# A change to a kernel

A Trainium2 kernel in raw Bass for eight cores. Each change is traced through the code before it is run; then its result is given, and at the end why.

## The inputs

From the reference program:

~~~python
D_MODEL = 1024
BATCH = 16
SEQ = 256
DEPTH = 2
DEC_BATCH = 4
DEC_SEQ = 1024
PAST_LEN = 512
GRID_W = 64
HEAD_DIM = 64
N_Q_HEADS = D_MODEL // 128
N_KV_HEADS = 2
GROUP = N_Q_HEADS // N_KV_HEADS
WINDOW = 128
ATTN_BLOCK = 128
ROPE_THETA = 10000.0
ROPE_AXIS_DIM = HEAD_DIM // 2
LRU_WIDTH = D_MODEL // 2
LRU_BLOCKS = 8
LRU_BLOCK_DIM = LRU_WIDTH // LRU_BLOCKS
LRU_CONV = 4
LRU_C = 8.0
CONF_WIDTH = D_MODEL // 2
CONF_CONV = 31
N_BRANCH = 3
BRANCH_WIDTH = D_MODEL // 2
Q_WIDTH = N_Q_HEADS * HEAD_DIM
KV_WIDTH = N_KV_HEADS * HEAD_DIM
IN_WIDTH = Q_WIDTH + 2 * KV_WIDTH + LRU_WIDTH + 2 * CONF_WIDTH
IN_SPLITS = (Q_WIDTH, Q_WIDTH + KV_WIDTH, Q_WIDTH + 2 * KV_WIDTH, Q_WIDTH + 2 * KV_WIDTH + LRU_WIDTH)
D_FF = 2816
FFN_CONV = 3
N_MOD = 6
ALPHA = (2 * DEPTH) ** 0.25
BETA = (8 * DEPTH) ** -0.25
LN_EPS = 1e-5
NEG_INF = -1e30
def setup_inputs(seed: int = 0) -> dict:
    key = jax.random.key(seed)
    ks = iter(jax.random.split(key, 48))
    f32 = jnp.float32
    def nrm(shape, scale):
        return jax.random.normal(next(ks), shape, f32) * scale
    u = jax.random.uniform(next(ks), (DEPTH, 2, LRU_WIDTH), f32, 0.9, 0.999)
    a_base = u ** (1.0 / LRU_C)
    lru_lambda = jnp.log(a_base) - jnp.log1p(-a_base)
    D = D_MODEL
    return {
        'x_prompt': nrm((BATCH, SEQ, D), 1.0),
        'x_sample': nrm((DEC_BATCH, DEC_SEQ, D), 1.0),
        'cache_k': nrm((DEC_BATCH, DEPTH, PAST_LEN, N_KV_HEADS, HEAD_DIM), 1.0),
        'cache_v': nrm((DEC_BATCH, DEPTH, PAST_LEN, N_KV_HEADS, HEAD_DIM), 1.0),
        'state_lru': nrm((DEC_BATCH, DEPTH, 2, LRU_WIDTH), 0.5),
        'c': nrm((DEC_BATCH, D), 1.0),
        'c_ctx': nrm((D,), 1.0),
        'w_mod': nrm((DEPTH, D, N_MOD * D), 0.5 * D ** -0.5),
        'b_mod': nrm((DEPTH, N_MOD * D), 0.01),
        'w_in': nrm((DEPTH, D, IN_WIDTH), D ** -0.5),
        'attn_sink': nrm((DEPTH, N_Q_HEADS), 1.0),
        'lru_conv_w': nrm((DEPTH, LRU_CONV, LRU_WIDTH), LRU_CONV ** -0.5),
        'lru_conv_b': nrm((DEPTH, LRU_WIDTH), 0.02),
        'lru_wa': nrm((DEPTH, 2, LRU_BLOCKS, LRU_BLOCK_DIM, LRU_BLOCK_DIM), LRU_BLOCK_DIM ** -0.5),
        'lru_ba': nrm((DEPTH, 2, LRU_WIDTH), 0.02),
        'lru_wx': nrm((DEPTH, 2, LRU_BLOCKS, LRU_BLOCK_DIM, LRU_BLOCK_DIM), LRU_BLOCK_DIM ** -0.5),
        'lru_bx': nrm((DEPTH, 2, LRU_WIDTH), 0.02),
        'lru_lambda': lru_lambda,
        'conf_dw_w': nrm((DEPTH, CONF_CONV, CONF_WIDTH), CONF_CONV ** -0.5),
        'conf_dw_b': nrm((DEPTH, CONF_WIDTH), 0.02),
        'conf_ln_g': 1.0 + nrm((DEPTH, CONF_WIDTH), 0.02),
        'conf_ln_b': nrm((DEPTH, CONF_WIDTH), 0.02),
        'w_branch': nrm((DEPTH, N_BRANCH, BRANCH_WIDTH, D), BRANCH_WIDTH ** -0.5),
        'w_merge': nrm((DEPTH, D, N_BRANCH * D), D ** -0.5),
        'b_merge': nrm((DEPTH, N_BRANCH * D), 0.02),
        'w_out': nrm((DEPTH, D, D), BETA * D ** -0.5),
        'ln1_g': 1.0 + nrm((DEPTH, D), 0.02),
        'ln1_b': nrm((DEPTH, D), 0.02),
        'ffn_w_up': nrm((DEPTH, D, 2 * D_FF), D ** -0.5),
        'ffn_conv_w': nrm((DEPTH, FFN_CONV, 2 * D_FF), FFN_CONV ** -0.5),
        'ffn_conv_b': nrm((DEPTH, 2 * D_FF), 0.02),
        'ffn_w_down': nrm((DEPTH, D_FF, D), BETA * D_FF ** -0.5),
        'ln2_g': 1.0 + nrm((DEPTH, D), 0.02),
        'ln2_b': nrm((DEPTH, D), 0.02),
    }
~~~

## The kernel

This version passes the check below. Parts that the changes do not touch are left out, as marked.

~~~python
from contextlib import ExitStack
import itertools
import numpy as np
import concourse.bass as bass
import concourse.mybir as mybir
from concourse.bass_utils import run_bass_kernel_spmd
F32 = mybir.dt.float32
BF16 = mybir.dt.bfloat16
AF = mybir.ActivationFunctionType
ALU = mybir.AluOpType
D = 1024
T = 1024
DEPTH = 2
# ... lines 14 to 21 left out
NSLOT = 4
# ... lines 23 to 34 left out
WIN_CHUNKS = ["kA", "v", "q0", "q1", "q2", "q3", "xb0", "xb1", "xb2", "xb3",
# ... lines 36 to 53 left out
def weight_tiles():
    names = []
    for l in range(DEPTH):
        if l == 0:
            names += [(("mod", 0, j), 8, 512) for j in range(4)]
        names += [(("win", l, j), 8, WIN_TILES[j][1]) for j in range(3)]
        names += [(("mod", l, j), 8, 512) for j in range(4, 12)]
        names += [(("win", l, 3), 8, 512), (("win", l, 4), 8, 512)]
        for n in range(8):
            names += [(("mg", l, n), 24, 128), (("br", l, n), 12, 128)]
            if l + 1 < DEPTH and 2 <= n < 6:
                names += [(("mod", l + 1, n - 2), 8, 512)]
# ... lines 66 to 69 left out
    for name, kc, ncols in names:
        own = name[0] != "mod" and name[:2] != ("win", 0)
# ... lines 72 to 91 left out
        self.ins = ins
    def then_inc(self, sig, event):
        sig.mark(event)
        if self.ins is not None:
            self.ins.then_inc(sig.sem, sig.step)
# ... lines 97 to 100 left out
    def wait_ge(self, sig, event):
        if self.e is None:
            return
        v = sig.value[event]
        if self.seen.get(sig, 0) < v:
            self.e.wait_ge(sig.sem, v)
            self.seen[sig] = v
    def matmul(self, out, lhsT, rhs, start, stop):
        return Ins(self.e and self.e.matmul(out, lhsT, rhs, start=start, stop=stop))
    def transpose(self, out, in_, identity):
        return Ins(self.e and self.e.transpose(out=out, in_=in_, identity=identity))
    def activation(self, out, in_, func, **kw):
        return Ins(self.e and self.e.activation(out=out, in_=in_, func=func, **kw))
# ... lines 114 to 121 left out
    def tensor_copy(self, out, in_):
        return Ins(self.e and self.e.tensor_copy(out=out, in_=in_))
# ... lines 124 to 131 left out
class Banks:
    def __init__(self):
        self.of = {}
# ... lines 135 to 138 left out
    def turn(self):
        b = self.i % 7
        self.i += 1
        return b
# ... lines 143 to 146 left out
    def turn8(self):
        b = self.i % 8
        self.i += 1
        return b
    def take(self, group, b):
        before = self.held.get(b)
        self.held[b] = group
        self.of[group] = b
        return before
def build_program():
# ... lines 157 to 173 left out
    ident_d = din("ident", [128, 128])
# ... lines 175 to 184 left out
    xT = sb("xT", [128, 8, T], F32)
    hT = sb("hT", [128, 8, T], BF16)
    wsl = sb("wsl", [128, NSLOT, SLOT_ELEMS], BF16)
    ident = sb("ident", [128, 128], F32)
# ... lines 189 to 196 left out
    modT = sb("modT", [128, DEPTH, 48], F32)
    der = sb("der", [128, 32], F32)
# ... lines 199 to 211 left out
    attnT = sb("attnT", [128, 4, T], BF16)
    lruT = sb("lruT", [128, 4, T], BF16)
# ... lines 214 to 225 left out
    psum = es.enter_context(nc.psum_tensor("ps", [128, 8, 512], F32))
# ... lines 227 to 234 left out
    def af32(off, shape):
        n = int(np.prod(shape[1:]))
        return shaped(arena[0:shape[0], off // 4:off // 4 + n], shape[1:])
    def abf(off, shape):
        n = int(np.prod(shape[1:]))
        return shaped(arena_b[0:shape[0], off // 2:off // 2 + n], shape[1:])
    def halves(ap):
        return ap.rearrange("p (s t) -> p s t", s=2)
    def by_flag(ap):
        return bass.broadcast_tensor_aps(ap, flag[:, 0:1].rearrange("p (a b) -> p a b", a=1))
    def segs(ap):
        return ap.rearrange("p (s t) -> p s t", s=NSEG)
    def tsl(th):
        return slice(th * 512, (th + 1) * 512)
    def V(l, name, col=0, n=1):
        o = _VOFF[name] + col
        return vecs[:, l, o:o + n]
    XIN = [af32(i * 4096, [128, 1024]) for i in range(8)]
    qT = abf(0, [128, 4, T])
    kT = abf(8192, [128, 2, T])
    ckT = abf(12288, [128, 2, 512])
    NPT = 6
    pt = [abf(16384 + i * 2048, [128, 2, 512]) for i in range(NPT)]
    kraw = af32(16384, [128, T])
    vraw = af32(20480, [128, T])
    vaug = abf(28672, [128, 4, 8, 128])
    cvaug = abf(36864, [128, 4, 4, 128])
    ktok = af32(40960, [128, 8, 128])
    vtok = af32(45056, [128, 8, 128])
    ckf = af32(49152, [128, 4, 128])
    cksf = af32(51200, [128, 4, 128])
    rsh = (af32(14336, [128, 512]), af32(55296, [128, 512]))
    rt1 = (af32(53248, [128, 512]), af32(57344, [128, 512]))
    rd = af32(57344, [128, 512])
    ob = af32(59392, [128, 512])
    xl = [af32(i * 4096, [128, T]) for i in range(2)]
    xlb = abf(8192, [128, T])
    w4 = [abf(10240, [128, 32, 32]), confT2[:, 2 * NSEG * UPP:2 * NSEG * UPP + 1024].rearrange("p (a b) -> p a b", a=32)]
    Ib = [[af32(12288 + (2 * i + d) * 4096, [128, T]) for d in range(2)] for i in range(2)]
    Ab = [af32(28672 + d * 4096, [128, T]) for d in range(2)]
    Sb = [af32(36864 + d * 4096, [128, T]) for d in range(2)]
    cvo = af32(45056, [128, 4, T])
    mergeT = abf(0, [128, 8, T])
    s01 = af32(16384, [128, 2, 2, 512])
    s2 = af32(24576, [128, 4, 512])
    m01 = af32(32768, [128, 4, 512])
    mtmp = af32(40960, [128, 2, 512])
    gtail = abf(0, [128, 2, T])
    gl = abf(4096, [128, 2, T])
    gt_ = af32(8192, [128, 2, T])
    dnw = abf(16384, [128, 4, NFF, 128])
    vt = af32(53248, [128, 2, T])
    taps = (gt_, vt)
    cmean, crstd, csq, ccv = af32(4096, [128, T]), af32(8192, [128, T]), abf(0, [128, 2, T]), abf(12288, [128, 2, T])
    mean2 = af32(38912, [128, 2, 512])
    rstd2 = af32(43008, [128, 2, 512])
    sq2 = abf(47104, [128, 3, 512])
    cv2 = abf(50176, [128, 3, 512])
    YT = [af32(o, [128, 1024]) for o in (4096, 8192, 12288, 53248, 57344, 16384, 20480, 24576)]
    def gTc(c):
        if c < 4:
            return lruT[:, c, :]
        if c < 8:
            return confT[:, c - 4, :]
        if c < 12:
            return attnT[:, c - 8, :]
# ... lines 301 to 306 left out
    wpos = {tile[0]: i for i, tile in enumerate(wtiles)}
    def slot_view(s, kc, ncols):
        return wsl[:, s, 0:kc * ncols].rearrange("p (k n) -> p k n", k=kc)
    def weight_source(kind, l, j, kc, ncols, off):
        if kind == "mod":
# ... lines 312 to 317 left out
    def wview(name):
        i = wpos[name]
        return slot_view(i % NSLOT, *wtiles[i][1:3])
# ... lines 321 to 324 left out
    ld = {n: sig("ld_" + n, 16) for n in ("ident", "vecs", "cond", "flag", "h0", "ropec", "ropes", "mask", "lruw", "stk")}
    xin_in = [sig("xin%d" % i, 16) for i in range(8)]
    w_in = [sig("w_in%d" % i, 16) for i in range(NSLOT)]
# ... lines 328 to 334 left out
    grp = sig("grp")
    pv_done = sig("pv_done")
    ln_sum = sig("ln_sum")
    by_act = sig("by_act")
    by_dve = sig("by_dve")
# ... lines 340 to 343 left out
    h_ok = sig("h_ok")
# ... lines 345 to 382 left out
    banks = Banks()
# ... lines 384 to 386 left out
    def PG(group):
        return psum[:, banks.of[group], :]
    def PG2(group):
        b = banks.of[group]
# ... lines 391 to 396 left out
    for c in range(4):
        for th in range(2):
            tl = [("ctx", kc, 0, 0) for kc in range(4)] + [("band",) + bt for bt in band_tiles(th)]
            for ti, t_ in enumerate(tl):
                att_tiles.append((c, th, ti, len(tl), t_))
# ... lines 402 to 407 left out
    def pe_bank(pe, group, b):
        before = banks.take(group, b)
        if before in by_act.value:
            pe.wait_ge(by_act, before)
        if before in by_dve.value:
            pe.wait_ge(by_dve, before)
        return PB(b)
    def pe_pair_at(pe, group, b0):
        for b in (b0, b0 + 1):
            before = banks.held.get(b)
            if before in by_act.value:
                pe.wait_ge(by_act, before)
            if before in by_dve.value:
                pe.wait_ge(by_dve, before)
            banks.held[b] = group
        banks.of[group] = b0
        return psum[:, b0:b0 + 2, :]
    def pe_weights(pe, name):
        i = wpos[name]
        pe.wait_ge(w_in[i % NSLOT], i)
        return wview(name)
    def pe_mod(pe, l, j, n4s=range(4)):
        wv = pe_weights(pe, ("mod", l, j))
        pe.wait_ge(scond_ok, 0)
        if n4s[0] == 0 and j == 0:
            pe_bank(pe, ("mod", l, "A"), MODB)
        elif n4s[0] == 0 and j == 4:
            pe_bank(pe, ("mod", l, "B"), MODB)
        ps = PB(MODB)
# ... lines 437 to 441 left out
        if n4s[-1] == 3:
            ins.then_inc(grp, ("mod", l, j))
            w_end[wpos[("mod", l, j)]] = ("mod", l, j)
    def pe_win(pe, l, cname, ths=(0, 1), turn=banks.turn):
        col = WIN_CHUNKS.index(cname) * 128
        j = [i for i, (c0, n_) in enumerate(WIN_TILES) if c0 <= col < c0 + n_][0]
        off = col - WIN_TILES[j][0]
        wv = pe_weights(pe, ("win", l, j))
        for th in ths:
            ps = pe_bank(pe, ("win", l, cname, th), turn())
            for kc in range(8):
                pe.wait_ge(h_ok, (l, 0, kc, th))
# ... lines 454 to 462 stand in the diff
                pe.wait_ge(by_act, ("win", l, "kA" if name == "k" else "v", th))
                ps = pe_bank(pe, ("tok", l, name, th), banks.turn8())
                for q in range(4):
                    blk = th * 4 + q
                    ins = pe.transpose(ps[:, q * 128:(q + 1) * 128], raw[:, blk * 128:(blk + 1) * 128], ident[:])
                ins.then_inc(grp, ("tok", l, name, th))
        for vi, (sig_, src) in enumerate(((ck_in, ckf), (cks_in, cksf))):
            pe.wait_ge(sig_, l)
            ps = pe_bank(pe, ("ck", l, vi), banks.turn8())
            for kc in range(4):
                ins = pe.transpose(ps[:, kc * 128:(kc + 1) * 128], src[:, kc, :], ident[:])
            ins.then_inc(grp, ("ck", l, vi))
    def pe_scores(pe, l, gi):
        c, th, ti, ntl, (kind, kb, jl, jh) = att_tiles[gi]
        g = c // 2
        pe.wait_ge(rot_ok, (l, "q%d" % c, th))
        ps = pe_pair_at(pe, ("S", l, gi), 2 * (gi % 2))
        ver = [0 if e_ == g else 1 for e_ in range(2)]
        own = [slice(64 * e_, 64 * e_ + 64) for e_ in range(2)]
        if kind == "ctx":
            pe.wait_ge(by_act, ("ck", l, 1))
            for e_ in range(2):
                ins = pe.matmul(ps[:, e_, :], ckT[own[e_], ver[e_], kb * 128:(kb + 1) * 128], qT[own[e_], c, tsl(th)],
                                start=True, stop=True)
        else:
            pe.wait_ge(rot_ok, (l, "kA", 1))
            pe.wait_ge(ld["mask"], 0)
# ... lines 490 to 497 left out
    def pe_values(pe, l, gi):
        c, th, ti, ntl, (kind, kb, jl, jh) = att_tiles[gi]
# ... lines 500 to 508 left out
        for e_ in range(2):
            group = ("O", l, c, th, e_)
            if ti == 0:
                pe_bank(pe, group, 4 + (2 * (c * 2 + th) + e_) % 3)
            vv = cvaug[:, g * 2 + e_, kb, :] if kind == "ctx" else vaug[:, g * 2 + e_, kb, :]
            ins = pe.matmul(PG(group)[:, q0:q1], vv, pt[gi % NPT][:, e_, 0:q1 - q0], start=(ti == 0), stop=(ti == ntl - 1))
            ins.then_inc(pv_done, (l, gi, e_))
    def pe_attn(pe, l):
        for gi in range(NT + LAG):
# ... lines 518 to 522 left out
            if gi == NT:
                banks.i = 0
# ... lines 525 to 527 left out
    def pe_pair(pe, group):
        return pe_pair_at(pe, group, 2 * banks.turn4())
    def pe_local_conv(pe, l, c):
        ps = pe_pair(pe, ("lc", l, c))
# ... lines 532 to 534 left out
        for th in range(2):
# ... lines 536 to 539 left out
    def pe_gates(pe, l, c):
        pe.wait_ge(ld["lruw"], l)
        pe.wait_ge(xlb_ok if c else xl_ok, (l, c))
        for d, gt in GATES:
            ps = pe_pair(pe, ("gt", l, c, d, gt))
            for th in range(2):
                ins = pe.matmul(ps[:, th, :], lruw[:, (d * 2 + gt) * 4 + c, :], xlb[:, tsl(th)], start=True, stop=True)
            ins.then_inc(grp, ("gt", l, c, d, gt))
    def pe_glu_in(pe, l, c):
        j = 3 + c // 2
        wv = pe_weights(pe, ("win", l, j))
        for i, name in enumerate(("a", "g")):
            off = (c % 2) * 256 + i * 128
            ps = pe_pair(pe, (name, l, c))
            for th in range(2):
                for kc in range(8):
                    ins = pe.matmul(ps[:, th, :], wv[:, kc, off:off + 128], hT[:, kc, tsl(th)], start=(kc == 0), stop=(kc == 7))
            ins.then_inc(grp, (name, l, c))
        w_end[wpos[("win", l, j)]] = ("g", l, c)
# ... lines 559 to 566 left out
        for th in range(2):
# ... lines 568 to 580 left out
    def pe_conf_sums(pe, l, c):
        if c == 0:
            for q in range(4):
                pe_bank(pe, ("cln", l, q), q)
# ... lines 585 to 587 left out
        for th in range(2):
            pe.matmul(PG(("cln", l, th)), onesb[:, :], ccv[:, c % 2, tsl(th)], start=(c == 0), stop=(c == 3))
            ins = pe.matmul(PG(("cln", l, 2 + th)), onesb[:, :], csq[:, c % 2, tsl(th)], start=(c == 0), stop=(c == 3))
        ins.then_inc(ln_sum, (l, "c", c))
    def pe_gate_in(pe, l, it, bank):
        n, th = it // 2, it % 2
        wg = pe_weights(pe, ("mg", l, n))
        for b in range(3):
            ps = pe_bank(pe, ("G", l, it, b), bank())
            for kc in range(8):
                ins = pe.matmul(ps, wg[:, b * 8 + kc, :], hT[:, kc, tsl(th)], start=(kc == 0), stop=(kc == 7))
            ins.then_inc(grp, ("G", l, it, b))
        w_end[wpos[("mg", l, n)]] = ("G", l, n * 2 + 1, 2)
    def pe_branch(pe, l, it, b, bank):
        n, th = it // 2, it % 2
# ... lines 603 to 609 left out
        src = (attnT, lruT, confT)[b]
        ps = pe_bank(pe, ("P", l, it, b), bank())
        for kc in range(4):
            ins = pe.matmul(ps, wb[:, 4 * b + kc, :], src[:, kc, tsl(th)], start=(kc == 0), stop=(kc == 3))
        ins.then_inc(grp, ("P", l, it, b))
        w_end[wpos[("br", l, n)]] = ("P", l, n * 2 + 1, 2)
    def pe_merge(pe, l):
# ... lines 617 to 633 left out
        pe_bank(pe, ("fin", l), 4)
        pe.transpose(PB(4)[0:32, 0:128], fin[:, :], ident[:]).then_inc(grp, ("fin", l))
        banks.i = 0
        for it in range(4):
            pe_branch(pe, l, it, 2, banks.turn)
        for it in range(4, 16):
            pe_gate_in(pe, l, it, banks.turn)
            for b in range(3):
                pe_branch(pe, l, it, b, banks.turn)
            if l + 1 < DEPTH and it % 2 == 1 and it < 12:
                pe_mod(pe, l + 1, (it - 5) // 2)
    def pe_sums(pe, l, tag, th, n):
        idx = th * 8 + n
        if n == 0:
            for q in range(2):
                pe_bank(pe, ("ln", l, tag, th, q), 4 + 2 * th + q)
        pe.wait_ge(consts, "ones")
        pe.wait_ge(ln_act, (l, tag, "copy", idx))
        pe.matmul(PG(("ln", l, tag, th, 0)), onesb[:, :], cv2[:, idx % 3, :], start=(n == 0), stop=(n == 7))
        pe.matmul(PG(("ln", l, tag, th, 1)), onesb[:, :], sq2[:, idx % 3, :], start=(n == 0),
                  stop=(n == 7)).then_inc(ln_sum, (l, tag, idx))
    def pe_out(pe, l):
        for idx in range(16 + LN_LAG):
            if idx < 16:
                th, n = idx // 8, idx % 8
                wv = pe_weights(pe, ("out", l, n // 4))
                pe.wait_ge(by_dve, ("P", l, 14 + th, 2))
                ps = pe_bank(pe, ("out", l, n, th), idx % 4)
                for kc in range(8):
                    ins = pe.matmul(ps, wv[:, kc, (n % 4) * 128:(n % 4 + 1) * 128], mergeT[:, kc, tsl(th)],
                                    start=(kc == 0), stop=(kc == 7))
                ins.then_inc(grp, ("out", l, n, th))
                w_end[wpos[("out", l, n // 4)]] = ("out", l, n, 1)
            if idx >= LN_LAG:
                pe_sums(pe, l, "1", (idx - LN_LAG) // 8, (idx - LN_LAG) % 8)
    def pe_up(pe, l, i, hv, th):
# ... lines 670 to 673 left out
        ps = PG2(group)
        co = hv * 256 + (i % 2) * 128
        for kc in range(8):
            pe.wait_ge(h_ok, (l, 1, kc, th))
            ins = pe.matmul(ps[:, th, :], wv[:, kc, co:co + 128], hT[:, kc, tsl(th)], start=(kc == 0), stop=(kc == 7))
        if th == 1:
            ins.then_inc(grp, group)
            w_end[wpos[("up", l, i // 2)]] = group
    def pe_ffn(pe, l):
        for th in range(2):
# ... lines 684 to 690 left out
        banks.i = 0
    def pe_dn_part(pe, l, th, n, k0, k1):
# ... lines 693 to 698 left out
        if k0 == 0:
            pe_bank(pe, group, (th * 8 + n) % 4)
        for kc in range(k0, k1):
            pe.wait_ge(gate_ok, (l, kc))
            ins = pe.matmul(PG(group), wv[:, kc, :], gTc(kc)[:, tsl(th)], start=(kc == 0), stop=(kc == NFF - 1))
        if k1 == NFF:
            ins.then_inc(grp, group)
            if n >= 4:
                w_end[wpos[("dn", l, n)]] = group
    def pe_yt(pe, tb, b0):
        for half in range(2):
            pe.wait_ge(xn_ok, (DEPTH - 1, "2", 7, tb // 4))
            ps = pe_bank(pe, ("yt", tb, half), b0 + half)
            for q in range(4):
                ins = pe.transpose(ps[:, q * 128:(q + 1) * 128], xT[:, half * 4 + q, tb * 128:(tb + 1) * 128], ident[:])
            ins.then_inc(grp, ("yt", tb, half))
    def pe_dn(pe, l):
        for n in range(3):
            pe_dn_part(pe, l, 0, n, 0, NFF - 2)
        for idx in range(16 + LN_LAG):
            if idx < 3:
                pe_dn_part(pe, l, 0, idx, NFF - 2, NFF)
            elif idx < 16:
                pe_dn_part(pe, l, idx // 8, idx % 8, 0, NFF)
            if idx >= LN_LAG:
                pe_sums(pe, l, "2", (idx - LN_LAG) // 8, (idx - LN_LAG) % 8)
            if l == DEPTH - 1 and idx in YT_AT:
                for tb in YT_AT[idx]:
# ... lines 727 to 741 stand in the diff
                    pe_mod(pe, 0, j)
            pe_attn_in(pe, l)
            pe_attn(pe, l)
            pe_lru(pe, l)
            pe_merge(pe, l)
            pe_out(pe, l)
            pe_ffn(pe, l)
            pe_dn(pe, l)
        for tb in range(4, 8):
            pe_yt(pe, tb, 2 * (tb % 2))
    def act_squares(act, l, tag, kind, th, n):
        idx = th * 8 + n
        act.wait_ge(by_dve, (kind, l, n, th))
        if idx >= 3:
            act.wait_ge(ln_sum, (l, tag, idx - 3))
        act.activation(sq2[:, idx % 3, :], xT[:, n, tsl(th)], AF.Square).then_inc(ln_act, (l, tag, "sq", idx))
        act.activation(cv2[:, idx % 3, :], xT[:, n, tsl(th)], AF.Copy).then_inc(ln_act, (l, tag, "copy", idx))
    def act_mean(act, l, tag, th):
        ps = PG(("ln", l, tag, th, 0))
        act.wait_ge(ln_sum, (l, tag, th * 8 + 7))
        act.activation(rstd2[:, th, :], ps, AF.Square, scale=1.0 / D).then_inc(ln_act, (l, tag, "msq", th))
        act.activation(mean2[:, th, :], ps, AF.Copy, scale=1.0 / D).then_inc(by_act, ("ln", l, tag, th, 0))
    def act_rstd(act, l, tag, th):
# ... lines 765 to 767 left out
        act.activation(rstd2[:, th, :], rstd2[:, th, :], AF.Exp, scale=-0.5).then_inc(ln_act, (l, tag, "rstd", th))
    def act_h(act, l, tag, th, c):
        act.wait_ge(ln_dve, (l, tag, "z", th, c))
        z = xT[:, c, tsl(th)]
        if tag == "2" and l + 1 == DEPTH:
            act.activation(z, z, AF.Identity, bias=V(l, "l2b", c, 1), scale=V(l, "l2g", c, 1)).then_inc(xn_ok, (l, tag, c, th))
# ... lines 774 to 776 left out
        act.activation(hT[:, c, tsl(th)], z, AF.Identity, bias=gb[:, part, 1, c:c + 1],
                       scale=gb[:, part, 0, c:c + 1]).then_inc(h_ok, (l if part else l + 1, part, c, th))
    def act_x(act, l, tag, c):
        act.wait_ge(h_ok, (l, 1, c, 1) if tag == "1" else (l + 1, 0, c, 1))
        g, b_ = ("l1g", "l1b") if tag == "1" else ("l2g", "l2b")
        act.activation(xT[:, c, :], xT[:, c, :], AF.Identity, bias=V(l, b_, c, 1), scale=V(l, g, c, 1)).then_inc(xn_ok, (l, tag, c))
    def act_yt(act, tb):
        act.wait_ge(grp, ("yt", tb, 0))
        act.activation(YT[tb][:, 0:512], PG(("yt", tb, 0)), AF.Copy).then_inc(by_act, ("yt", tb, 0))
# ... lines 786 to 799 left out
                for tb in YT_AT.get(n + 8, ()):
                    act_yt(act, tb)
        act_mean(act, l, tag, 1)
        act_rstd(act, l, tag, 1)
        for c in range(8):
            act_h(act, l, tag, 1, c)
    def act_prepare(act):
        for l in range(DEPTH):
            act.activation(derl[:, l, 8:16], V(l, "llam", 0, 8), AF.Exp, scale=-1.0).then_inc(pre_act, (l, "exp"))
            act.activation(esink[:, l, :], V(l, "sink", 0, 8), AF.Exp).then_inc(pre_act, (l, "sink"))
# ... lines 810 to 823 stand in the diff
        act.wait_ge(grp, ("win", l, "v", th))
# ... lines 825 to 830 stand in the diff
        for th in range(2):
            act_attn_in(act, l, th)
        for name, tok in (("k", ktok), ("v", vtok)):
            for th in range(2):
                group = ("tok", l, name, th)
                act.wait_ge(grp, group)
                act.activation(tok[:, th * 4:(th + 1) * 4, :], PG(group).rearrange("p (q t) -> p q t", q=4),
                               AF.Copy).then_inc(by_act, group)
        for vi in range(2):
            act.wait_ge(grp, ("ck", l, vi))
            act.activation(ckT[:, vi, :], PG(("ck", l, vi)), AF.Copy).then_inc(by_act, ("ck", l, vi))
        for gi in range(NT):
# ... lines 843 to 847 left out
            if kind == "ctx":
                act.wait_ge(consts, "ctxb")
                act.activation(pt[gi % NPT], ps, AF.Exp, scale=0.125, bias=ctxb[:, 0:1]).then_inc(by_act, ("S", l, gi))
            else:
                n = (jh - jl + 1) * 128
                act.activation(pt[gi % NPT][:, :, 0:n], ps[:, :, 0:n], AF.Exp, scale=0.125).then_inc(by_act, ("S", l, gi))
    def act_xl(act, l, c):
# ... lines 855 to 857 left out
        act.activation(two(xl[c % 2]), PG2(("lc", l, c)), AF.Identity, bias=V(l, "lcb", c, 1)).then_inc(by_act, ("lc", l, c))
    def act_lru_gates(act, l, c):
        act.wait_ge(pre_dve, "half")
        for d, gt in GATES:
# ... lines 862 to 871 left out
            act.activation(two(dst), PG2(group), AF.Tanh, bias=derl[:, l, o:o + 1], scale=0.5).then_inc(by_act, group)
    def act_decay(act, l, c):
        act.wait_ge(pre_dve, "lam")
        for d in range(2):
# ... lines 876 to 879 left out
            act.activation(Ab[d], Sb[d], AF.Exp, bias=clh, scale=clh).then_inc(exp_ok, (l, c, d))
            act.wait_ge(exp_ok, (l, c, d))
            act.activation(Sb[d], Ab[d], AF.Square).then_inc(sqr_ok, (l, c, d))
    def act_glu_gate(act, l, c):
        act.wait_ge(grp, ("g", l, c))
        act.activation(two(cvo[:, c, :]), PG2(("g", l, c)), AF.Tanh, scale=0.5).then_inc(by_act, ("g", l, c))
    def act_root(act, l, c):
        for d in range(2):
            act.wait_ge(sqr_ok, (l, c, d))
            act.activation(Sb[d], Sb[d], AF.Sqrt, bias=0.25, scale=-0.25).then_inc(root_ok, (l, c, d))
    def act_conv_out(act, l, c):
        act.wait_ge(grp, ("cc", l, c))
        act.activation(two(cvo[:, c, :]), PG2(("cc", l, c)), AF.Identity, bias=V(l, "cb", c, 1)).then_inc(by_act, ("cc", l, c))
    def act_lru(act, l):
# ... lines 894 to 897 left out
        act.activation(xlb, xl[0], AF.Copy).then_inc(xl_ok, (l, 0))
# ... lines 899 to 905 left out
    def act_conf_square(act, l, c):
        act.wait_ge(by_dve if c < 3 else by_act, ("cc", l, c))
# ... lines 908 to 911 left out
    def act_gate(act, l, it):
        n = it // 2
        for b in range(3):
            act.wait_ge(grp, ("G", l, it, b))
            if b < 2:
                if it >= 2:
                    act.wait_ge(by_dve, ("P", l, it - 2, b))
                dst = s01[:, it % 2, b, :]
            else:
                if it >= 4:
                    act.wait_ge(by_dve, ("P", l, it - 4, 2))
                dst = s2[:, it % 4, :]
            act.activation(dst, PG(("G", l, it, b)), AF.Tanh, bias=hbm[:, l, b * 8 + n:b * 8 + n + 1],
                           scale=0.5).then_inc(by_act, ("G", l, it, b))
    def act_merge(act, l):
# ... lines 927 to 935 left out
        for th in range(2):
            ps = PG(("cln", l, th))
            act.wait_ge(ln_sum, (l, "c", 3))
            act.activation(crstd[:, tsl(th)], ps, AF.Square, scale=inv).then_inc(ln_act, (l, "c", "msq", th))
            act.activation(cmean[:, tsl(th)], ps, AF.Copy, scale=inv).then_inc(by_act, ("cln", l, th))
# ... lines 941 to 944 left out
        act.activation(crstd, crstd, AF.Exp, scale=-0.5).then_inc(ln_act, (l, "c", "rstd"))
        act_gate(act, l, 3)
        for c in range(4):
            act.wait_ge(ln_dve, (l, "c", "norm", c))
            act.activation(confT[:, c, :], cvo[:, c, :], AF.Silu, bias=V(l, "clb", c, 1),
                           scale=V(l, "clg", c, 1)).then_inc(conf_ok, (l, c))
# ... lines 951 to 953 left out
        act.activation(fint[:, :], PG(("fin", l))[0:32, 0:128], AF.Copy).then_inc(by_act, ("fin", l))
# ... lines 955 to 958 left out
    def act_ffn(act, l):
        for i in range(NFF + 1):
            if i < NFF:
                if i >= 2:
                    act.wait_ge(gate_ok, (l, i - 2))
                for hv in range(2):
                    act.wait_ge(grp, ("up", l, i, hv))
                    act.activation(two(taps[hv][:, i % 2, :]), PG2(("up", l, i, hv)), AF.Identity, bias=V(l, "fcb", hv * 22 + i, 1),
                                   scale=V(l, "fcw", 44 + hv * 22 + i, 1)).then_inc(centre, (l, i, hv))
            if i >= 1:
                c = i - 1
                act.wait_ge(by_dve, ("up", l, c, 0))
                if c >= 2:
                    act.wait_ge(gate_ok, (l, c - 2))
                act.activation(gl[:, c % 2, :], gt_[:, c % 2, :], AF.Gelu_apprx_tanh).then_inc(gelu_ok, (l, c))
                if 1 <= c <= 8:
                    act_x(act, l, "1", c - 1)
    def act_program(act):
        act.wait_ge(ld["ident"], 0)
        act.activation(identb[:], ident[:], AF.Copy).then_inc(identb_ok, 0)
        act.wait_ge(ld["cond"], 0)
# ... lines 980 to 990 stand in the diff
            act_merge(act, l)
            act_proj_ln(act, l, "1", "out")
            act_ffn(act, l)
            act_proj_ln(act, l, "2", "dn")
        for tb in range(4, 8):
            act_yt(act, tb)
    def dve_mod_a(dve, l):
        dve.wait_ge(grp, ("mod", l, 3))
        dve.tensor_tensor(modT[:, l, 0:16], PB(MODB)[:, 0:16], V(l, "bmod", 0, 16), ALU.add).then_inc(by_dve, ("mod", l, "A"))
        dve.wait_ge(by_dve, ("mod", l, "A"))
        dve.tensor_scalar(der[:, 0:8], modT[:, l, 8:16], 1.0, ALU.add).then_inc(mod_ok, (l, "A"))
        if l > 0:
            dve.wait_ge(mod_ok, (l, "A"))
            dve.tensor_tensor(gb[:, 0, 0, :], der[:, 0:8], V(l - 1, "l2g", 0, 8), ALU.mult)
            dve.tensor_tensor(gb[:, 0, 1, :], der[:, 0:8], V(l - 1, "l2b", 0, 8), ALU.mult).then_inc(mod_ok, (l, "bs"))
            dve.wait_ge(mod_ok, (l, "bs"))
            dve.tensor_tensor(gb[:, 0, 1, :], gb[:, 0, 1, :], modT[:, l, 0:8], ALU.add).then_inc(mod_ok, (l, "gb"))
    def dve_mod_b(dve, l):
        dve.wait_ge(grp, ("mod", l, 11))
        dve.tensor_tensor(modT[:, l, 16:48], PB(MODB)[:, 16:48], V(l, "bmod", 16, 32), ALU.add).then_inc(by_dve, ("mod", l, "B"))
        dve.wait_ge(by_dve, ("mod", l, "B"))
        dve.tensor_scalar(der[:, 8:16], modT[:, l, 16:24], 0.5 / ALPHA, ALU.mult)
        dve.tensor_scalar(der[:, 24:32], modT[:, l, 40:48], 1.0 / ALPHA, ALU.mult)
        dve.tensor_scalar(der[:, 16:24], modT[:, l, 32:40], 1.0, ALU.add).then_inc(mod_ok, (l, "sc2"))
        dve.wait_ge(mod_ok, (l, "sc2"))
        dve.tensor_tensor(gb[:, 1, 0, :], der[:, 16:24], V(l, "l1g", 0, 8), ALU.mult)
        dve.tensor_tensor(gb[:, 1, 1, :], der[:, 16:24], V(l, "l1b", 0, 8), ALU.mult).then_inc(mod_ok, (l, "bs2"))
        dve.wait_ge(mod_ok, (l, "bs2"))
        dve.tensor_tensor(gb[:, 1, 1, :], gb[:, 1, 1, :], modT[:, l, 24:32], ALU.add).then_inc(mod_ok, (l, "B"))
    def dve_prepare(dve):
# ... lines 1021 to 1023 left out
        for l in range(DEPTH):
            dve.tensor_scalar(derl[:, l, 16:32], V(l, "lba", 0, 16), 0.5, ALU.mult)
            dve.tensor_scalar(hbm[:, l, :], V(l, "bm", 0, 24), 0.5, ALU.mult).then_inc(pre_dve, "half")
# ... lines 1027 to 1033 left out
    def dve_rope(dve, l, name, th):
        group = ("win", l, name, th)
        t1, sh = rt1[th], rsh[th]
        if name == "kA":
            src = kraw[:, tsl(th)]
            dve.wait_ge(by_act, group)
        else:
            src = PG(group)
            dve.wait_ge(grp, group)
        dve.stream_shuffle(sh, src, SWAP16).then_inc(rope_ok, (l, name, th, "shuffle"))
        dve.tensor_tensor(t1, src, ropec[:, tsl(th)], ALU.mult).then_inc(by_dve, group)
        dve.wait_ge(rope_ok, (l, name, th, "shuffle"))
        dve.tensor_tensor(sh, sh, ropes[:, tsl(th)], ALU.mult).then_inc(rope_ok, (l, name, th, "sin"))
        dve.wait_ge(by_dve, group)
        dve.wait_ge(rope_ok, (l, name, th, "sin"))
        if name == "kA":
            dve.tensor_tensor(kT[0:64, 1, tsl(th)], t1[64:128, :], sh[64:128, :], ALU.add)
            dve.tensor_tensor(kT[64:128, 1, tsl(th)], t1[0:64, :], sh[0:64, :], ALU.add)
            dve.tensor_tensor(kT[:, 0, tsl(th)], t1, sh, ALU.add).then_inc(rot_ok, (l, name, th))
# ... lines 1053 to 1064 stand in the diff
        dve.tensor_scalar(xbpad[:, :, 0:3, SEG + 2:SEG + 3], xbpad[:, :, 1:4, 2:3], flag[:, 0:1], ALU.mult).then_inc(xbh_ok, l)
        gi = -1
        for c in range(4):
            for th in range(2):
                gi += 4 + len(band_tiles(th))
                dve.wait_ge(pre_act, (l, "sink"))
                if (c, th) == (3, 1):
                    dve_mod_b(dve, l)
                if (c, th) != (0, 0):
                    dve.wait_ge(attn_ok, (l, c if th else c - 1, 1 - th))
                for e_ in range(2):
# ... lines 1076 to 1078 left out
                    ps = PG(group)
                    dve.wait_ge(pv_done, (l, gi, e_))
                    dve.tensor_scalar(rd[own, :], ps[oth, :], esink[own, l, 2 * c + e_:2 * c + e_ + 1], ALU.add).then_inc(rd_ok, (l, c, th, e_))
                    dve.tensor_copy(ob[own, :], ps[own, :]).then_inc(by_dve, group)
# ... lines 1083 to 1085 left out
                dve.wait_ge(by_dve, ("O", l, c, th, 1))
                dve.tensor_tensor(attnT[:, c, tsl(th)], ob, rd, ALU.mult).then_inc(attn_ok, (l, c, th))
# ... lines 1088 to 1095 left out
    def dve_glu(dve, l, c):
# ... lines 1097 to 1101 left out
        dve.scalar_tensor_tensor(u[:, :, 15:15 + SEG], segs(cvo[:, c, :]), 1.0, PGS(("a", l, c)), ALU.add,
                                 ALU.mult).then_inc(by_dve, ("a", l, c))
        dve.wait_ge(by_dve, ("a", l, c))
# ... lines 1105 to 1128 left out
    def dve_lru(dve, l):
        dve.wait_ge(ld["h0"], 0)
        if l > 0:
            dve.wait_ge(grp, ("fin", l - 1))
        for c in range(4):
# ... lines 1134 to 1140 left out
            dve.tensor_tensor(lruT[:, c, :], Ib[c % 2][0], Ib[c % 2][1], ALU.add).then_inc(lru_ok, (l, c))
            if c > 0:
                dve_conv_out(dve, l, c - 1)
    def dve_conv_out(dve, l, c):
        dve.wait_ge(grp, ("cc", l, c))
        dve.tensor_scalar(two(cvo[:, c, :]), PG2(("cc", l, c)), V(l, "cb", c, 1), ALU.add).then_inc(by_dve, ("cc", l, c))
    def dve_conf_copy(dve, l, c):
        dve.wait_ge(by_dve if c < 3 else by_act, ("cc", l, c))
# ... lines 1149 to 1151 left out
    def dve_conf_var(dve, l):
        for th in range(2):
            r_ = crstd[:, tsl(th)]
            dve.wait_ge(ln_act, (l, "c", "msq", th))
            dve.scalar_tensor_tensor(r_, PG(("cln", l, 2 + th)), 1.0 / 512, r_, ALU.mult,
                                     ALU.subtract).then_inc(by_dve, ("cln", l, 2 + th))
            dve.wait_ge(by_dve, ("cln", l, 2 + th))
# ... lines 1159 to 1167 left out
    def dve_gated(dve, l, it, b):
# ... lines 1169 to 1177 left out
        if b == 2:
            dve.scalar_tensor_tensor(dst, gate, 1.0, PG(("P", l, it, b)), ALU.add, ALU.mult).then_inc(m2_ok, (l, it))
            dve.wait_ge(m2_ok, (l, it))
            dve.wait_ge(m01_ok, (l, it))
            dve.tensor_tensor(mergeT[:, it // 2, tsl(it % 2)], m01[:, it % 4, :], dst, ALU.add).then_inc(by_dve, ("P", l, it, 2))
        else:
            dve.scalar_tensor_tensor(dst, gate, 1.0, PG(("P", l, it, b)), ALU.add, ALU.mult).then_inc(by_dve, ("P", l, it, b))
        if b == 1:
            dve.wait_ge(by_dve, ("P", l, it, 1))
# ... lines 1187 to 1212 left out
    def dve_residual(dve, l, kind, gcol, n, th):
# ... lines 1214 to 1219 left out
        dve.scalar_tensor_tensor(xT[:, n, tsl(th)], PG((kind, l, n, th)), der[:, gcol + n:gcol + n + 1],
                                 xT[:, n, tsl(th)], ALU.mult, ALU.add).then_inc(by_dve, (kind, l, n, th))
    def dve_var(dve, l, tag, th):
        r_ = rstd2[:, th, :]
        dve.wait_ge(ln_act, (l, tag, "msq", th))
        dve.scalar_tensor_tensor(r_, PG(("ln", l, tag, th, 1)), 1.0 / D, r_, ALU.mult,
                                 ALU.subtract).then_inc(by_dve, ("ln", l, tag, th, 1))
        dve.wait_ge(by_dve, ("ln", l, tag, th, 1))
        dve.tensor_scalar(r_, r_, 0.0, ALU.max, EPS_F, ALU.add).then_inc(ln_dve, (l, tag, "var", th))
    def dve_centre(dve, l, tag, th, c):
        z = xT[:, c, tsl(th)]
# ... lines 1231 to 1233 left out
    def dve_scale(dve, l, tag, th, c):
        z = xT[:, c, tsl(th)]
# ... lines 1236 to 1238 left out
    def dve_yt(dve, tb):
        dve.wait_ge(grp, ("yt", tb, 1))
        dve.tensor_copy(YT[tb][:, 512:1024], PG(("yt", tb, 1))).then_inc(by_dve, ("yt", tb, 1))
# ... lines 1242 to 1263 left out
    def dve_ffn(dve, l):
        dve.wait_ge(pre_dve, "fcwf")
        for i in range(NFF + 1):
            if i < NFF:
                for hv in range(2):
# ... lines 1269 to 1271 left out
                    dve.scalar_tensor_tensor(y[:, :, 1:SEG], ps[:, :, 0:SEG - 1], V(l, "fcw", o, 1), y[:, :, 1:SEG], ALU.mult, ALU.add)
                    dve.scalar_tensor_tensor(y[:, 1:4, 0:1], ps[:, 0:3, SEG - 1:SEG], fcwf[:, l, 0, hv, i:i + 1], y[:, 1:4, 0:1],
                                             ALU.mult, ALU.add).then_inc(vtap, (l, i, hv, 0))
                    dve.wait_ge(vtap, (l, i, hv, 0))
                    dve.scalar_tensor_tensor(y[:, 0:3, SEG - 1:SEG], ps[:, 1:4, 0:1], fcwf[:, l, 1, hv, i:i + 1], y[:, 0:3, SEG - 1:SEG],
                                             ALU.mult, ALU.add)
                    dve.scalar_tensor_tensor(y[:, :, 0:SEG - 1], ps[:, :, 1:SEG], V(l, "fcw", 88 + o, 1), y[:, :, 0:SEG - 1],
                                             ALU.mult, ALU.add).then_inc(by_dve, group)
    def dve_program(dve):
        dve.memset(onesb[:], 1.0).then_inc(consts, "ones")
        dve.wait_ge(ld["flag"], 0)
# ... lines 1283 to 1292 stand in the diff
            dve_lru(dve, l)
            dve_merge(dve, l)
            dve_proj_ln(dve, l, "out", 8, "1")
            dve_ffn(dve, l)
            dve_proj_ln(dve, l, "dn", 24, "2")
        for tb in range(4, 8):
            dve_yt(dve, tb)
    def pool_weights(pool, upto):
        while pool.tile <= min(upto, len(wtiles) - 1):
            i = pool.tile
            if i >= NSLOT:
                pool.wait_ge(grp, w_end.get(i - NSLOT))
            (kind, l, j), kc, ncols, off = wtiles[i]
            pool.dma_start(slot_view(i % NSLOT, kc, ncols), weight_source(kind, l, j, kc, ncols, off)).then_inc(w_in[i % NSLOT], i)
            pool.tile = i + 1
    def pool_use(pool, name, ahead=NSLOT - 1):
        pool_weights(pool, wpos[name] + ahead)
    def pool_taps(pool, l, c):
        if c == 0:
            pool.wait_ge(pv_done, (l, NT - 1, 1))
            pool.wait_ge(ld["stk"], 0)
        if c >= 2:
            pool.wait_ge(grp, ("cc", l, c - 2))
        eye, taps_ = bass.broadcast_tensor_aps(stk[:, :].rearrange("p (a b) -> p a b", a=1),
                                               V(l, "cw", 32 * c, 32).rearrange("p (a b) -> p a b", b=1))
        pool.tensor_tensor(w4[c % 2], eye, taps_, ALU.mult).then_inc(w4_ok, (l, c))
    def pool_lru(pool, l):
        pool_use(pool, ("win", l, 3))
        pool_taps(pool, l, 0)
        pool_taps(pool, l, 1)
        pool_use(pool, ("win", l, 4))
        pool_taps(pool, l, 2)
        pool_taps(pool, l, 3)
# ... lines 1326 to 1336 stand in the diff
            if l > 0:
                pool.wait_ge(grp, ("fin", l - 1))
            pool.dma_start(lruw[:], lruw_d[l]).then_inc(ld["lruw"], l)
            pool.wait_ge(h_ok, (l, 0, 7, 1))
            for e_ in range(2):
                pool.memset(cvaug[:, e_::2, :, 64 - 64 * e_:128 - 64 * e_], 1.0).then_inc(ones_ok, (l, "ctx", e_))
            for e_ in range(2):
                pool.memset(vaug[:, e_::2, :, 64 - 64 * e_:128 - 64 * e_], 1.0).then_inc(ones_ok, (l, "band", e_))
            pool.memset(xbpad[:, :, 0, 0:2], 0.0).then_inc(pads, (l, "xb", 0))
            pool.memset(xbpad[:, :, 3, SEG + 2:SEG + 3], 0.0).then_inc(pads, (l, "xb", 1))
# ... lines 1347 to 1357 left out
            for j in range(3):
                pool_use(pool, ("win", l, j))
            pool_use(pool, ("mod", l, 4))
# ... lines 1361 to 1367 left out
            for j in range(5, 12):
                pool_use(pool, ("mod", l, j))
            pool_lru(pool, l)
            for n in range(8):
                pool_use(pool, ("mg", l, n))
                pool_use(pool, ("br", l, n), NSLOT - 2)
            for j in range(2):
                pool_use(pool, ("out", l, j))
            for c in range(NFF):
                if c % 2 == 0:
                    pool_use(pool, ("up", l, c // 2))
                if c % 4 == 2 and c < 16:
                    pool.wait_ge(by_dve, ("P", l, 15, 2))
                    pool.dma_start(dnw[:, c // 4, :, :], weight_source("dn", l, c // 4, NFF, 128, DN_OFF[(l, c // 4)])).then_inc(dnw_in, (l, c // 4))
                pool.wait_ge(gelu_ok, (l, c))
                pool.wait_ge(by_dve, ("up", l, c, 1))
                pool.tensor_tensor(gTc(c), vt[:, c % 2, :], gl[:, c % 2, :], ALU.mult).then_inc(gate_ok, (l, c))
            for n in range(4, 8):
                pool_use(pool, ("dn", l, n))
    def sp_program(sp):
        sp.dma_start(ident[:], ident_d).then_inc(ld["ident"], 0)
        sp.dma_start(vecs[:], vecs_d.rearrange("l p n -> p l n")).then_inc(ld["vecs"], 0)
        sp.dma_start(condt[:], cond_d).then_inc(ld["cond"], 0)
        sp.dma_start(flag[:], flag_d).then_inc(ld["flag"], 0)
# ... lines 1392 to 1397 stand in the diff
            sp.dma_start(ckf, ck_d[l].rearrange("(k p) n -> p k n", p=128)).then_inc(ck_in, l)
            sp.dma_start(cksf[:, :, 0:64], ck_d[l][:, 64:128].rearrange("(k p) n -> p k n", p=128)).then_inc(cks_in, l)
            sp.dma_start(cksf[:, :, 64:128], ck_d[l][:, 0:64].rearrange("(k p) n -> p k n", p=128)).then_inc(cks_in, l)
            sp.wait_ge(by_act, ("tok", l, "k", 1))
            sp.dma_start(nk_d[l].rearrange("(b p) n -> p b n", p=128), ktok).then_inc(st_k, l)
            sp.wait_ge(by_act, ("tok", l, "v", 1))
            sp.dma_start(nv_d[l].rearrange("(b p) n -> p b n", p=128), vtok).then_inc(st_v, l)
            for c in range(4):
                sp.wait_ge(uh_ok, (l, c))
                if c > 0:
                    sp.wait_ge(grp, ("cc", l, c - 1))
                n = NSEG * UPP - 3
                for g in range(4):
                    for s in range(4):
                        sp.dma_start(u4f[32 * s:32 * s + 32, g, 0:n],
                                     URAW[c % 2][32 * g:32 * g + 32, s:s + n]).then_inc(u4_in, (l, c, g, s))
            sp.wait_ge(by_act, ("fin", l))
            sp.dma_start(nh_d[l], fint[:, :]).then_inc(st_h, l)
        for tb in range(8):
            sp.wait_ge(by_act, ("yt", tb, 0))
            sp.wait_ge(by_dve, ("yt", tb, 1))
            sp.dma_start(y_d[tb * 128:(tb + 1) * 128, :], YT[tb]).then_inc(st_y[tb], 0)
        for l in range(DEPTH):
            sp.wait_ge(st_k, l)
            sp.wait_ge(st_v, l)
            sp.wait_ge(st_h, l)
        for tb in range(8):
            sp.wait_ge(st_y[tb], 0)
# ... lines 1426 to 1472 left out
    for th in range(2):
# ... lines 1474 to 1483 left out
def _weight_tile(mats, w_in_ext, name):
# ... lines 1485 to 1492 left out
    if kind == "win":
# ... lines 1494 to 1500 left out
def _prep_shared(inp):
    sh = {}
    w_in = np.asarray(inp["w_in"], np.float32)
# ... lines 1504 to 1524 left out
    sh["w_in_ext"] = np.ascontiguousarray(w_in[:, :, cols])
# ... lines 1526 to 1562 left out
    sh["ident"] = np.eye(128, dtype=np.float32)
# ... lines 1564 to 1586 left out
    for core in range(8):
# ... lines 1588 to 1625 left out
    for core in range(8):
# ... lines 1627 to 1638 left out
~~~

## The check

Each version is built for the chip and then run in the instruction-level simulator with its race detector on. The run must end, and the outputs must be finite and agree with the reference within bounds. A version can fail by a data race, a semaphore race, a deadlock, NaN or inf, wrong values, a read of memory that it has not written, or a refusal by the build. The simulator fills memory that was never written with NaN and refuses most reads of bytes that still belong to an earlier tile.

## Change 1, to the kernel above

~~~diff
--- before.py
+++ after.py
@@ -454,9 +454,21 @@
                 ins = pe.matmul(ps, wv[:, kc, off:off + 128], hT[:, kc, tsl(th)], start=(kc == 0), stop=(kc == 7))
             ins.then_inc(grp, ("win", l, cname, th))
         w_end[wpos[("win", l, j)]] = ("win", l, cname, 1)
+    def pe_xt(pe, tb):
+        for half in range(2):
+            pe.wait_ge(ld["ident"], 0)
+            pe.wait_ge(xin_in[tb], 0)
+            ps = pe_bank(pe, ("xt", tb, half), banks.turn8())
+            for q in range(4):
+                c = half * 4 + q
+                ins = pe.transpose(ps[:, q * 128:(q + 1) * 128], XIN[tb][:, c * 128:(c + 1) * 128], ident[:])
+            ins.then_inc(grp, ("xt", tb, half))
     def pe_attn_in(pe, l):
         for th in range(2):
             for cname in WIN_CHUNKS[:10]:
+                if l == 0 and th == 0 and cname == "xb2":
+                    for tb in range(4, 8):
+                        pe_xt(pe, tb)
                 pe_win(pe, l, cname, (th,), banks.turn8)
         for name, raw in (("k", kraw), ("v", vraw)):
             for th in range(2):
@@ -727,15 +739,8 @@
                     pe_yt(pe, tb, 4)
     def pe_program(pe):
         banks.again()
-        for tb in range(8):
-            for half in range(2):
-                pe.wait_ge(ld["ident"], 0)
-                pe.wait_ge(xin_in[tb], 0)
-                ps = pe_bank(pe, ("xt", tb, half), banks.turn())
-                for q in range(4):
-                    c = half * 4 + q
-                    ins = pe.transpose(ps[:, q * 128:(q + 1) * 128], XIN[tb][:, c * 128:(c + 1) * 128], ident[:])
-                ins.then_inc(grp, ("xt", tb, half))
+        for tb in range(4):
+            pe_xt(pe, tb)
         for l in range(DEPTH):
             if l == 0:
                 for j in range(4):
@@ -810,14 +815,17 @@
         for l in range(DEPTH):
             act.wait_ge(pre_dve, (l, "plus"))
             act.activation(derl[:, l, 0:8], derl[:, l, 8:16], AF.Ln).then_inc(pre_act, (l, "log"))
-    def act_first_h(act):
+    def act_xt(act, tb):
+        act.wait_ge(grp, ("xt", tb, 0))
+        act.activation(xT[:, 0:4, tb * 128:(tb + 1) * 128], PG(("xt", tb, 0)).rearrange("p (q t) -> p q t", q=4),
+                       AF.Copy).then_inc(by_act, ("xt", tb, 0))
+    def act_first_h(act, th):
         act.wait_ge(mod_ok, (0, "A"))
-        for th in range(2):
-            act.wait_ge(by_dve, ("xt", 4 * th + 3, 1))
-            act.wait_ge(by_act, ("xt", 4 * th + 3, 0))
-            for c in range(8):
-                act.activation(hT[:, c, tsl(th)], xT[:, c, tsl(th)], AF.Identity, bias=modT[:, 0, c:c + 1],
-                               scale=der[:, c:c + 1]).then_inc(h_ok, (0, 0, c, th))
+        act.wait_ge(by_dve, ("xt", 4 * th + 3, 1))
+        act.wait_ge(by_act, ("xt", 4 * th + 3, 0))
+        for c in range(8):
+            act.activation(hT[:, c, tsl(th)], xT[:, c, tsl(th)], AF.Identity, bias=modT[:, 0, c:c + 1],
+                           scale=der[:, c:c + 1]).then_inc(h_ok, (0, 0, c, th))
     def act_attn_in(act, l, th):
         act.wait_ge(grp, ("win", l, "kA", th))
         act.activation(kraw[:, tsl(th)], PG(("win", l, "kA", th)), AF.Copy).then_inc(by_act, ("win", l, "kA", th))
@@ -825,6 +833,10 @@
         act.activation(vraw[:, tsl(th)], PG(("win", l, "v", th)), AF.Copy).then_inc(by_act, ("win", l, "v", th))
         for c in range(4):
             group = ("win", l, "xb%d" % c, th)
+            if l == 0 and th == 0 and c == 2:
+                for tb in range(4, 8):
+                    act_xt(act, tb)
+                act_first_h(act, 1)
             act.wait_ge(grp, group)
             act.activation(xbpad[:, c, 2 * th:2 * th + 2, 2:2 + SEG], halves(PG(group)), AF.Copy).then_inc(by_act, group)
     def act_attn(act, l):
@@ -980,11 +992,9 @@
         act.activation(scond[:], condt[:], AF.Silu).then_inc(scond_ok, 0)
         act.wait_ge(ld["vecs"], 0)
         act_prepare(act)
-        for tb in range(8):
-            act.wait_ge(grp, ("xt", tb, 0))
-            act.activation(xT[:, 0:4, tb * 128:(tb + 1) * 128], PG(("xt", tb, 0)).rearrange("p (q t) -> p q t", q=4),
-                           AF.Copy).then_inc(by_act, ("xt", tb, 0))
-        act_first_h(act)
+        for tb in range(4):
+            act_xt(act, tb)
+        act_first_h(act, 0)
         for l in range(DEPTH):
             act_attn(act, l)
             act_lru(act, l)
@@ -1053,12 +1063,22 @@
         else:
             dve.tensor_tensor(qT[:, int(name[1]), tsl(th)], t1, sh, ALU.add).then_inc(rot_ok, (l, name, th))
         dve.wait_ge(rot_ok, (l, name, th))
+    def dve_xt(dve, tb):
+        dve.wait_ge(grp, ("xt", tb, 1))
+        dve.tensor_copy(xT[:, 4:8, tb * 128:(tb + 1) * 128],
+                        PG(("xt", tb, 1)).rearrange("p (q t) -> p q t", q=4)).then_inc(by_dve, ("xt", tb, 1))
     def dve_attn(dve, l):
         dve.wait_ge(ld["ropec"], 0)
         dve.wait_ge(ld["ropes"], 0)
         for th in range(2):
             for name in ("kA", "q0", "q1", "q2", "q3"):
+                if l == 0 and th == 0 and name == "q3":
+                    for tb in range(4, 6):
+                        dve_xt(dve, tb)
                 dve_rope(dve, l, name, th)
+            if l == 0 and th == 0:
+                for tb in range(6, 8):
+                    dve_xt(dve, tb)
         dve.wait_ge(ld["flag"], 0)
         dve.wait_ge(by_act, ("win", l, "xb3", 1))
         dve.tensor_scalar(xbpad[:, :, 1:4, 0:2], xbpad[:, :, 0:3, SEG:SEG + 2], flag[:, 0:1], ALU.mult)
@@ -1283,10 +1303,8 @@
         dve.tensor_scalar(ctxb[:], flag[:], -1.0, ALU.add, -NEGM, ALU.mult).then_inc(consts, "ctxb")
         dve.wait_ge(ld["vecs"], 0)
         dve_prepare(dve)
-        for tb in range(8):
-            dve.wait_ge(grp, ("xt", tb, 1))
-            dve.tensor_copy(xT[:, 4:8, tb * 128:(tb + 1) * 128],
-                            PG(("xt", tb, 1)).rearrange("p (q t) -> p q t", q=4)).then_inc(by_dve, ("xt", tb, 1))
+        for tb in range(4):
+            dve_xt(dve, tb)
         dve_mod_a(dve, 0)
         for l in range(DEPTH):
             dve_attn(dve, l)
@@ -1326,11 +1344,12 @@
     def pool_program(pool):
         pool.tile = 0
         pool_weights(pool, NSLOT - 1)
+        pool_use(pool, ("mod", 0, 1))
         pool.dma_start(ropec[:], ropec_d).then_inc(ld["ropec"], 0)
         pool.dma_start(ropes[:], ropes_d).then_inc(ld["ropes"], 0)
+        for j in range(2, 4):
+            pool_use(pool, ("mod", 0, j))
         pool.dma_start(maskb[:], maskb_d).then_inc(ld["mask"], 0)
-        for j in range(4):
-            pool_use(pool, ("mod", 0, j))
         pool.wait_ge(identb_ok, 0)
         pool.wait_ge(ld["vecs"], 0)
         for l in range(DEPTH):
@@ -1392,6 +1411,9 @@
         sp.dma_start(h0t[:], h0_d).then_inc(ld["h0"], 0)
         sp.dma_start(stk[:], stk_d).then_inc(ld["stk"], 0)
         for tb in range(8):
+            if tb == 4:
+                first = wpos[("win", 0, 0)]
+                sp.wait_ge(w_in[first % NSLOT], first)
             sp.dma_start(XIN[tb], x_d[tb * 128:(tb + 1) * 128, :]).then_inc(xin_in[tb], 0)
         for l in range(DEPTH):
             sp.wait_ge(h_ok, (l, 0, 7, 1))
~~~

### Trace

1. The diff, hunk by hunk.
 - PE: new `pe_xt` (XIN, PSUM via `turn8`, `grp`). Tiles 4 to 7 move into `pe_attn_in` at l=0, th=0, before "xb2".
 - PE prologue: tiles 0 to 3 only, with `turn8` instead of `turn`.
 - ACT: `act_xt` split out, and `act_first_h` takes `th`. Tiles 4 to 7 and the second half of h move to before the xb2 copy.
 - DVE: `dve_xt` for tiles 4 and 5 before q3, and for 6 and 7 after q3.
 - Pool: rope and mask loads are reordered around the weight tiles.
 - SP: loads of XIN[4] to XIN[7] wait for `w_in` of `("win", 0, 0)`.

2. Banks of the prologue. If `banks.again()` leaves `i` at 0 (its body is left out), tiles 0 to 3 with two halves take banks 0 to 7. The value of `MODB` is left out. Whichever bank it is, `pe_bank(pe, ("mod", l, "A"), MODB)` waits on the former holder's `by_act` or `by_dve`. ACT and DVE evict tiles 0 to 3 before they need the mod result, so no cycle arises there.

3. Banks in th=0. Starting from i=8, kA takes 0, v takes 1, q0 to q3 take 2 to 5, xb0 takes 6 and xb1 takes 7. Then tile 4 takes 0 and 1, tile 5 takes 2 and 3, tile 6 takes 4 and 5, and tile 7 takes 6 and 7. If DVE has to evict tile 5 before q3, can PE have issued it? Tile 5 needs banks 2 and 3, so it needs q0 and q1 rotated, and both come earlier on DVE. Tile 6 half 1 reuses q3's bank, and DVE runs q3 before `for tb in range(6, 8)`. Tile 7 needs xb0 and xb1, which ACT copies before its `c == 2` branch. xb2 then needs bank 0 back from ACT's tile 4 copy, which precedes ACT's wait for xb2. This order is free of a cycle.

4. Second half of h. `act_first_h(act, 1)` waits for `("xt", 7, 1)` from DVE and `("xt", 7, 0)` from ACT itself. DVE reaches tile 7 after q3 without needing h of th=1. PE's th=1 groups wait for `h_ok (0, 0, kc, 1)`. The h_ok events keep their old order, th=0 then th=1. This holds.

5. Pool and SP. `pool_use(pool, ("mod", 0, 1))` goes up to tile 1+3=4, which is win 0, in slot 0. It waits for the end of mod 0, which PE reaches after tiles 0 to 3. SP's wait is on slot 0, event 4, so SP is released. The later `pool_use` calls load tiles 5 and 6, win 1 and win 2, before Pool's `pool.wait_ge(h_ok, (l, 0, 7, 1))`. The ten chunks of 128 columns, 1280 in all, precede the glu tiles 3 and 4, so they lie in win 0 to 2 and are present. The rope tables are issued before tiles 5 and 6, so DVE is fed. No deadlock shows.

6. Memory of the late tiles. `XIN = [af32(i * 4096, [128, 1024]) ...]` places XIN[4] at bytes 16384 to 20480, XIN[5] at 20480 to 24576, XIN[6] at 24576 to 28672 and XIN[7] at 28672 to 32768. These must now stay intact during the th=0 projections. Which arena writes run in that window?
 - qT is 0 to 8192, kT 8192 to 12288, and rsh[0] 14336 to 16384. These cover XIN[0] to XIN[3] only. Those are already transposed, as `h_ok` of th=0 implies.
 - vaug, 28672 to 36864, covers XIN[7]. Pool's memset comes after `h_ok (0, 0, 7, 1)`, which follows all transposes. Closed.
 - pt, from 16384, is written only in the scores loop, after everything here.
 - kraw is `af32(16384, [128, T])` and vraw is `af32(20480, [128, T])`. These are exactly XIN[4] and XIN[5].

7. Following kraw. `act.activation(kraw[:, tsl(th)], PG(("win", l, "kA", th)), AF.Copy)` at th=0 writes 16384 to 18432, the first 512 columns of XIN[4]. ACT runs it right after `act.wait_ge(grp, ("win", l, "kA", th))`. It precedes the `c == 2` branch, and PE's kA group comes eight chunks ahead of `pe_xt(pe, 4)`. vraw does the same to XIN[5][:, 0:512].

8. Is the load of XIN[4] ordered against that write? SP issues it after `sp.wait_ge(w_in[first % NSLOT], first)`. The kA matmul waits on that same event through `pe_weights`. So both sides descend from the arrival of one weight tile, and neither waits for the other. ACT's wait for kA says nothing of `xin_in[4]`, and the only printed waiter on `xin_in[4]` is PE in `pe_xt`, later. A DMA write and a ACT write to the same bytes are therefore unordered. The Trainium skill's DMA page gives the completion semaphore as the only ordering an author has, and nothing consumes it before the copy. The same holds for XIN[5] against vraw, and for DVE's rope read of kraw against the load.

9. PE's side. Tile 4 half 0 takes bank 0 after kA, if step 2's start holds, so `pe_bank` waits for `by_act` of kA. The transposes of `XIN[4][:, 0:512]` then follow the kraw write. If the load landed first, they read K values in place of x; if it landed last, kraw holds x and K is ruined for rope and for the new-k output. Either arrival order damages data, so wrong values lie beneath the race. No printed line moves XIN or kraw away from each other in this version.

10. Operands. The transposes, copies and activations are the old ones moved into helpers, with the same shapes and engines. `first = wpos[("win", 0, 0)]` is defined earlier. Nothing here invites a refusal.

11. Weighing. Deadlock, semaphore order and legality close. The overlap of XIN[4] and XIN[5] with kraw and vraw does not. The load and ACT's copy are unordered on every schedule, which the race detector should report before any output comparison. Wrong values would be the second form. The forecast is a data race.

Verdict before the run: it fails with a data race (chance of passing: 3 in 100).

### Result

The version failed with a data race.

~~~text
RaceCondition: Single-core race (core 0)
WRITE(sb_arena) without proper synchronization with prior op WRITE(sb_arena) that updates xin4 to 16, but this WRITE only waited on xin4 >= 0. The prior op is SDMA packets on HWDGE queue of SP (qSPDynamicHW) engines 0,1,2,3,4,5,6,7,8,9,10,11,12,13,14,15 (#10 on engine 0).
Prior Instruction I-12140 :  SP DMACopy out=[dt.float32@sb_arena_set+4096:[[15360, 128], [1, 1024]]] in=[dt.float32@x_set+524288:[[1024, 128], [1, 1024]]] queue=qSPDynamicHW mode=Copy oob_is_err=True cce_op=AluOpType.bypass single_packet=False ant_dge_precooked=True  update:S[xin4]+=16
Current Instruction I-7675 : ACT Activation out=[dt.float32@sb_arena_set+4096:[[15360, 128], [1, 512]]] in=[dt.float32@ps_set:[[4096, 128], [1, 512]], 0, 1, 0] func=ActivationFunctionType.Copy  update:S[by_act]++1
~~~

## Trying a fix

Steps 6 to 8 found this fault. The prior operation, I-12140, is the load of XIN[4]: float offset 4096 is byte 16384 of sb_arena, its source offset 524288 is row 512, and it raises xin4 to 16. The current one, I-7675, is ACT's 512-column copy into kraw. XIN[5] against vraw is the same slip, mended too.

~~~diff
--- before.py
+++ after.py
@@ -250,5 +250,5 @@
         o = _VOFF[name] + col
         return vecs[:, l, o:o + n]
-    XIN = [af32(i * 4096, [128, 1024]) for i in range(8)]
+    XIN = [af32(o, [128, 1024]) for o in (0, 4096, 8192, 12288, 40960, 45056, 24576, 28672)]
     qT = abf(0, [128, 4, T])
     kT = abf(8192, [128, 2, T])
~~~

XIN[4] and XIN[5] take the bytes of ktok and vtok, 40960 to 49152, inside the 61440-byte arena. ACT writes those only after its waits on all late transposes, and kraw and vraw no longer meet a pending load or a later read. XIN[6] and XIN[7] stay clear until the second half of h. The banks and waits recount without a cycle. The remaining risk is a left-out early arena write or a second fault hidden by the first. Chance of passing: 88 in 100.

The patched version passed the check.

The pass bears out the cause. The patch cures the fault: the late loads and the copies into `kraw` and `vraw` no longer share bytes. It adds no wait and gives up no part of the change. It also settles, for the simulator, the forecast's doubt about an early arena write or a hidden second fault. The moves of `XIN[4]` and `XIN[5]` were tested only together, and the patched version was not run on a chip.

## Why change 1 failed

A DMA's write issued by SP and another engine's access to the same bytes need a wait between them, or a chain of waits that leads from one to the other; a wait that both share gives neither an order over the other. The rule comes from the message, and the Trainium skill's DMA page agrees that only the full completion count shows landed data. In the passing kernel every transpose, with its `xin_in` wait, preceded the first h and therefore kA. A chip would be harmed (not run): x or K is overwritten in either arrival order.

The trace in hindsight. The forecast was right, and by the real cause: steps 7 and 8 decide the case and hold. Step 9's wrong values are the same overlap, not a second fault; the patched version has moved the tiles, so it lacks them. Step 6's list of writes in the window is incomplete: "These cover XIN[0] to XIN[3] only" is true of the three buffers named, but the list omits `rt1[0]`, at 53248, which the same rope writes at th=0; it touches no XIN tile, before or after the patch. Bank numbers in steps 2, 3 and 9 rest on the left-out start of `banks.i`. The pass settles the deadlock doubts of steps 3 to 5 for the simulator.

To carry over. When loads into a shared arena are moved later, list every buffer at the same byte offsets that is used in the new window, and check that each write to it is ordered: either it comes after the load's completion and the last read of the loaded data, or the load waits for it and for its last reader.
